# A change to a kernel

A Trainium2 kernel in Tile. Each change is traced through the code before it is run; then its result is given, and at the end why.

## The inputs

From the reference program:

~~~python
D_MODEL = 1024
BATCH = 1
SEQ = 1024
DEPTH = 2
HEAD_DIM = 64
NSA_HEADS = 4
NSA_KV_HEADS = 1
CMP_LEN = 32
CMP_STRIDE = 16
CMP_HIDDEN = 128
SEL_BLOCK = 64
SEL_TOP = 16
NSA_WINDOW = 512
MLA_HEADS = 4
MLA_Q_RANK = 256
MLA_KV_RANK = 128
MLA_NOPE = 64
MLA_ROPE = 32
MLA_V = 64
ROPE_THETA = 10000.0
SWA_HEADS = 8
SWA_KV_HEADS = 1
SWA_WINDOW = 128
REL_BUCKETS = 32
REL_MAX_DIST = 512
N_BIAS_HEADS = NSA_HEADS + SWA_HEADS
Q_BLOCK = 128
NORM_EPS = 1e-6
NEG = -1e30
BIG = 1e9
W_A = NSA_HEADS * HEAD_DIM
W_B = MLA_HEADS * MLA_V
W_C = SWA_HEADS * HEAD_DIM
D_MIX = W_A + W_B + W_C
A_Q = NSA_HEADS * HEAD_DIM
A_KV = 6 * NSA_KV_HEADS * HEAD_DIM
A_GATE = 3 * NSA_HEADS
B_CQ = MLA_Q_RANK
B_CKV = MLA_KV_RANK
B_KR = MLA_ROPE
C_Q = SWA_HEADS * HEAD_DIM
C_KV = 2 * SWA_KV_HEADS * HEAD_DIM
IN_SIZES = (A_Q, A_KV, A_GATE, B_CQ, B_CKV, B_KR, C_Q, C_KV, D_MIX)
D_IN = A_Q + A_KV + A_GATE + B_CQ + B_CKV + B_KR + C_Q + C_KV + D_MIX
_drawn_inputs = setup_inputs
def setup_inputs(seed: int = 0) -> dict:
    key = jax.random.key(seed)
    ks = jax.random.split(key, 14)
    f32 = jnp.float32
    def nrm(k, shape, scale):
        return jax.random.normal(k, shape, f32) * scale
    return {
        'x': nrm(ks[0], (BATCH, SEQ, D_MODEL), 1.0),
        'w_in': nrm(ks[1], (DEPTH, D_MODEL, D_IN), D_MODEL ** -0.5),
        'w_out': nrm(ks[2], (DEPTH, D_MIX, D_MODEL), D_MIX ** -0.5),
        'norm_pre': 1.0 + nrm(ks[3], (DEPTH, D_MODEL), 0.05),
        'norm_post': 1.0 + nrm(ks[4], (DEPTH, D_MODEL), 0.05),
        'cmp_pos': nrm(ks[5], (DEPTH, 2, CMP_LEN, HEAD_DIM), 0.1),
        'cmp_w1': nrm(ks[6], (DEPTH, 2, CMP_LEN * HEAD_DIM, CMP_HIDDEN), (CMP_LEN * HEAD_DIM) ** -0.5),
        'cmp_w2': nrm(ks[7], (DEPTH, 2, CMP_HIDDEN, HEAD_DIM), CMP_HIDDEN ** -0.5),
        'mla_q_norm': 1.0 + nrm(ks[8], (DEPTH, MLA_Q_RANK), 0.05),
        'mla_w_uq': nrm(ks[9], (DEPTH, MLA_Q_RANK, MLA_HEADS * (MLA_NOPE + MLA_ROPE)), MLA_Q_RANK ** -0.5),
        'mla_kv_norm': 1.0 + nrm(ks[10], (DEPTH, MLA_KV_RANK), 0.05),
        'mla_w_ukv': nrm(ks[11], (DEPTH, MLA_KV_RANK, MLA_HEADS * (MLA_NOPE + MLA_V)), MLA_KV_RANK ** -0.5),
        'swa_sinks': nrm(ks[12], (DEPTH, SWA_HEADS), 0.5),
        'rel_bias': nrm(ks[13], (N_BIAS_HEADS, REL_BUCKETS), 0.5),
    }
def setup_inputs(seed=0):
    import zlib
    import numpy as np
    out = dict(_drawn_inputs(seed))
    spreads = {}
    factors = {'mla_q_norm': 3.186, 'swa_sinks': 7.5}
    for name, (base, spread) in spreads.items():
        noise = np.random.default_rng([zlib.crc32(name.encode()), seed]).standard_normal(out[name].shape)
        drawn = base * np.exp(spread * noise) if base else spread * noise
        out[name] = __import__('jax').numpy.asarray(drawn.astype(out[name].dtype))
    for name, factor in factors.items():
        out[name] = (out[name] * factor).astype(out[name].dtype)
    return out
~~~

## The kernel

This version passes the check below.

~~~python
import math
from contextlib import ExitStack
import numpy as np
import concourse.bass as bass
import concourse.tile as tile
from concourse import mybir
from concourse._compat import with_exitstack
from concourse.masks import make_identity
F16 = mybir.dt.float16
F32 = mybir.dt.float32
AF = mybir.ActivationFunctionType
OP = mybir.AluOpType
T = 1024
D = 1024
DEPTH = 2
NT = T // 128
KT = D // 128
EPS = 1e-6
SW = 256.0
SQ = 16.0
SP = 256.0
SM = 16.0
SEVAC = SQ / SW
ALPHA = 0.125 / (SQ * SQ)
ALPHA_B = 96.0 ** -0.5 / (SQ * SQ)
OSCALE = 1.0 / (SP * SQ)
NC_CMP = T // 16 - 1
MASKED = -1e30 / ALPHA
L_A = 1151
L_W = 255
L_C = 383
L_M = 126
O_A = 0
O_W = O_A + L_A
O_C = O_W + L_W
O_M = O_C + L_C
L_ALL = O_M + 16 * L_M
def t5_bucket(dist):
    dist = np.maximum(dist, 0)
    large = 16 + (np.log(np.maximum(dist, 1).astype(np.float32) / np.float32(16))
                  / np.float32(math.log(512 / 16)) * np.float32(16)).astype(np.int32)
    return np.where(dist < 16, dist, np.minimum(large, 31))
def bucket_rows():
    d_a = 1023 - np.arange(L_A)
    d_w = 639 - np.arange(L_W)
    d_c = 255 - np.arange(L_C)
    b, m = np.meshgrid(np.arange(16), np.arange(L_M), indexing="ij")
    d_m = (16 * (63 - m) + b - 31).reshape(-1)
    rows = np.zeros((33, L_ALL), np.float32)
    col = 0
    for d, ok in ((d_a, d_a >= 0), (d_w, d_w < 512), (d_c, (d_c >= 0) & (d_c < 128)), (d_m, d_m >= 0)):
        r = np.where(ok, t5_bucket(d), 32)
        rows[r, col + np.arange(d.size)] = 1.0
        col += d.size
    return rows
def rope_rows():
    half = 16
    inv = np.float32(10000.0) ** (-np.arange(half, dtype=np.float32) / np.float32(half))
    ang = (np.arange(T, dtype=np.float32)[:, None] * inv[None, :]).astype(np.float32)
    c = np.cos(ang.astype(np.float64)).astype(np.float32).T * np.float32(SEVAC)
    s = np.sin(ang.astype(np.float64)).astype(np.float32).T * np.float32(SEVAC)
    r = np.stack([np.tile(np.concatenate([c, c]), (4, 1)), np.tile(np.concatenate([-s, s]), (4, 1))], axis=1)
    return r.reshape(128, 2, 2, 512).transpose(2, 0, 1, 3)
def causal_strip():
    p = np.arange(128)[:, None]
    c = np.arange(128)[None, :]
    return np.where(p - c >= 0, 0.0, -1e30 / ALPHA_B).astype(np.float32)
def row_mask():
    return (np.arange(128) >= 31).astype(np.float32).reshape(128, 1)
@with_exitstack
def trunk(ctx, tc, a, out):
    nc = tc.nc
    pool = ctx.enter_context(tc.tile_pool(name="sb", bufs=1))
    psum = ctx.enter_context(tc.tile_pool(name="ps", bufs=1, space=bass.MemoryType.PSUM))
    uid = [0]
    def sb(shape, dtype, tag, bufs=1):
        uid[0] += 1
        return pool.tile(shape, dtype, tag=tag, name=f"{tag}_{uid[0]}", bufs=bufs)
    def view(base, off, shape, dtype):
        size = math.prod(shape[1:])
        v = base[:shape[0], off:off + (size if dtype == F32 else size // 2)]
        if dtype != F32:
            v = v.bitcast(dtype)
        if len(shape) > 2:
            names = "abcd"[:len(shape) - 1]
            v = v.rearrange(f"p ({' '.join(names)}) -> p {' '.join(names)}", **dict(zip(names, shape[1:])))
        return v
    BUFS = {"S": 3, "T": 2, "O": 1, "J": 2}
    def ps(tag):
        uid[0] += 1
        return psum.tile([128, 512], F32, tag=tag, name=f"ps{tag}_{uid[0]}", bufs=BUFS[tag])
    def split(src, scale, hi, lo):
        nc.scalar.activation(hi, src, AF.Copy, scale=scale)
        nc.vector.scalar_tensor_tensor(lo, src, scale, hi, op0=OP.mult, op1=OP.subtract)
    def dma(o, i):
        nc.sync.dma_start(o, i)
    class Ring:
        def __init__(self, base, off, size, slot=1):
            self.base, self.off, self.size, self.slot, self.at, self.live = base, off, size, slot, 0, []
        def take(self, shape, dtype):
            n = math.prod(shape[1:])
            n = n if dtype == F32 else n // 2
            if self.at + n > self.size:
                self.at = 0
            assert all(b <= self.at or a >= self.at + n for a, b in self.live)
            self.live.append((self.at, self.at + n))
            at = self.off + self.at
            self.at += -(-n // self.slot) * self.slot
            return view(self.base, at, shape, dtype)
        def done(self):
            self.live.pop(0)
    arena = sb([128, 7168], F32, "arena")
    HL = ((0, 0), (0, 1), (1, 0))
    ident = sb([128, 128], F32, "ident")
    make_identity(nc, ident)
    half_neg = sb([128, 8], F32, "halfneg")
    nc.vector.memset(half_neg, -0.5)
    cstrip = sb([128, 128], F32, "cstrip")
    rmask = sb([128, 1], F32, "rmask")
    zero = sb([128, 1], F32, "zero")
    nc.vector.memset(zero, 0.0)
    rows_d = nc.dram_tensor("bias_rows", (12, L_ALL), F32, kind="Internal").ap()
    rep_a = nc.dram_tensor("bias_rows_a", (4, 128, O_C), F32, kind="Internal").ap()
    rep_c = nc.dram_tensor("bias_rows_c", (8, 128, L_C), F32, kind="Internal").ap()
    z_d = nc.dram_tensor("gate_rows", (T, D), F32, kind="Internal").ap()
    x1_d = nc.dram_tensor("x_mid", (T, D), F32, kind="Internal").ap()
    def turn_by_dma(o, i):
        nc.sync.dma_start_transpose(o, i)
    def rstd_of(dst, ss, scale, n):
        nc.vector.tensor_scalar(dst, ss, scale, EPS, op0=OP.mult, op1=OP.add)
        nc.gpsimd.tensor_tensor(dst, dst, half_neg[:, :n], op=OP.pow)
    def row_bc(src, l, n):
        return bass.AP(tensor=src.tensor, offset=src.offset + l * n, ap=[[0, 128], [1, n]])
    def rows_ap(h, off, ap):
        return bass.AP(tensor=rows_d.tensor, offset=rows_d.offset + h * L_ALL + off, ap=ap)
    def strip_ap(r, h, off, n):
        pitch = r.shape[2]
        return bass.AP(tensor=r.tensor, offset=r.offset + h * 128 * pitch + off + 127, ap=[[pitch - 1, 128], [1, n]])
    plan = []
    for l in range(DEPTH):
        plan += [(l, g, h) for g in (10, 0, 12, 13, 1, 11, 4, 5, 3, 2, 6, 7, 8, 9, 20, 21, 22, 23) for h in range(2)]
    loaded = {}
    pending = list(plan)
    SIZE = {10: 8 * 204, 11: 1536}
    def load_next():
        if not pending:
            return
        l, g, h = pending.pop(0)
        n = SIZE.get(g, 2048) // 2
        ws = sb([128, T], F32, "ringS", 3)
        if g < 10:
            src = a["w_in"][l, g]
        elif g == 10:
            src = a["w_v"][l]
        elif g == 11:
            src = a["w_up"][l]
        elif g < 20:
            src = a["cmp_w1"][l, g - 12]
        else:
            src = a["w_out"][l, :, (g - 20) * 2048:(g - 19) * 2048]
        dma(ws[:, :n], src[:, h * n:(h + 1) * n])
        loaded[l, g, h] = ws
    def split_half(l, g, h, hi, lo):
        n = SIZE.get(g, 2048) // 2
        ws = loaded.pop((l, g, h))
        split(ws[:, :n], SW, hi[:, h * n:(h + 1) * n], lo[:, h * n:(h + 1) * n])
    def split_into(l, g, hi, lo):
        for h in range(2):
            split_half(l, g, h, hi, lo)
            load_next()
    def bias_setup():
        relT = sb([33, 12], F32, "relT")
        nc.vector.memset(relT[32:33, :], MASKED)
        dma(relT[:32, :], a["relT"])
        nc.vector.tensor_scalar(relT[:32, :], relT[:32, :], 1.0 / ALPHA, None, op0=OP.mult)
        for c0 in range(0, L_ALL, 1024):
            n = min(1024, L_ALL - c0)
            oh = arena[:33, 2048 + c0 % 2048:2048 + c0 % 2048 + T]
            dma(oh[:, :n], a["buckets"][:, c0:c0 + n])
            rw = arena[:12, 4096 + c0 % 2048:4096 + c0 % 2048 + T]
            for s in range(0, n, 512):
                m = min(512, n - s)
                p = ps("S")
                nc.tensor.matmul(p[:12, :m], relT, oh[:, s:s + m], start=True, stop=True)
                nc.scalar.activation(rw[:, s:s + m], p[:12, :m], AF.Copy)
            dma(rows_d[:, c0:c0 + n], rw[:, :n])
        for h in range(4):
            dma(rep_a[h], rows_ap(h, 0, [[0, 128], [1, O_C]]))
        for h in range(8):
            dma(rep_c[h], rows_ap(4 + h, O_C, [[0, 128], [1, L_C]]))
    def normed(hT, xt, xn, gpre, t, hl=None):
        ss = sb([128, 1], F32, "ss", 3)
        nc.scalar.activation(xn, xt, AF.Square, accum_out=ss)
        rs = sb([128, 1], F32, "rs", 3)
        rstd_of(rs, ss, 1.0 / D, 1)
        nc.vector.scalar_tensor_tensor(xn, xt, rs, gpre, op0=OP.mult, op1=OP.mult)
        if hl is not None:
            split(xn, 1.0, hl[:, 0], hl[:, 1])
            for i in range(2):
                turn_by_dma(hT[:, i, :, t * 128:(t + 1) * 128], hl[:, i])
            return
        for h in range(2):
            p = ps("T")
            for k in range(4):
                c = (4 * h + k) * 128
                nc.tensor.transpose(p[:, k * 128:(k + 1) * 128], xn[:, c:c + 128], ident)
            split(p.rearrange("p (k t) -> p k t", k=4), 1.0, hT[:, 0, 4 * h:4 * h + 4, t * 128:(t + 1) * 128],
                  hT[:, 1, 4 * h:4 * h + 4, t * 128:(t + 1) * 128])
    def first_norm(hT):
        r = sb([128, 4128], F32, "R16")
        gpre = view(arena, 0, [128, D], F32)
        for t in range(NT):
            xt = view(r, 1024 * (t % 4), [128, D], F32)
            dma(xt, a["x"][t * 128:(t + 1) * 128, :])
            if t == 0:
                dma(gpre, row_bc(a["norm_pre"], 0, D))
            if t in (1, 2, 3):
                load_next()
            normed(hT, xt, sb([128, D], F32, ("x", "tmp")[t % 2]), gpre, t)
    class Layer:
        pass
    def project(L, wh, sub, c, p):
        w = wh.rearrange("p s (k c) -> p s k c", k=KT)
        for k in range(KT):
            for i, (x, y) in enumerate(HL):
                nc.tensor.matmul(p, w[:, x, k, sub * 128:(sub + 1) * 128], L.hT[:, y, k, c * 512:(c + 1) * 512],
                                 start=(k == 0 and i == 0), stop=(k == KT - 1 and i == 2))
    def by_token(L, wh, width, t, p):
        w = wh.rearrange("p s (k c) -> p s k c", k=KT)
        for k in range(KT):
            for i, (x, y) in enumerate(((0, 0), (1, 0), (0, 1))):
                nc.tensor.matmul(p, L.hT[:, y, k, t * 128:(t + 1) * 128], w[:, x, k, :width],
                                 start=(k == 0 and i == 0), stop=(k == KT - 1 and i == 2))
    def split_w(l, g, base=None):
        n = SIZE.get(g, 2048)
        wh = view(sb([128, 2048], F32, "W", 2) if base is None else base, 0, [128, 2, n], F16)
        split_into(l, g, wh[:, 0], wh[:, 1])
        return wh
    def parts_of(L, p, scale=SEVAC):
        L.ntmp += 1
        t = view(L.sz, 512 * (L.ntmp % 2), [128, 2, 512], F16)
        split(p, scale, t[:, 0], t[:, 1])
        return t
    def all_parts(L, p, c):
        if c == 0:
            L.npair += 1
            L.pair = view(L.sz if L.npair % 2 else sb([128, D], F32, "x"), 0, [128, 2, T], F16)
        cs = slice(c * 512, (c + 1) * 512)
        split(p, SEVAC, L.pair[:, 0, cs], L.pair[:, 1, cs])
        return L.pair if c else None
    def stack(L, p, dst, h, c):
        t = all_parts(L, p, c)
        if t is not None:
            dma(dst[0:64, h], t[:64, 0])
            dma(dst[64:128, h], t[:64, 1])
            dma(dst[64:128, h + 1], t[64:, 0])
            dma(dst[0:64, h + 1], t[64:, 1])
    def rope_table(c):
        t = view(sb([128, D], F32, "x"), 0, [128, 2, 512], F32)
        dma(t, a["rope"][c])
        return t
    def turned(u, us, v, vs, table):
        t = view(sb([128, D], F32, "tmp"), 0, [128, 2, 512], F32)[us]
        nc.vector.tensor_tensor(t[:, 0], u[us], table[us, 0], op=OP.mult)
        nc.vector.tensor_tensor(t[:, 1], v[vs], table[vs, 1], op=OP.mult)
        nc.vector.tensor_tensor(t[:, 0], t[:, 0], t[:, 1], op=OP.add)
        return t[:, 0]
    def latent_tile(L, p, n, xn):
        ss = sb([128, 1], F32, "ss", 3)
        nc.scalar.activation(xn, p, AF.Square, scale=1.0 / SW, accum_out=ss)
        rs = sb([128, 1], F32, "rs", 3)
        rstd_of(rs, ss, 1.0 / n, 1)
        nc.vector.tensor_scalar(xn, p, rs, 1.0 / SW, op0=OP.mult, op1=OP.mult)
    def gained(ps_, g, hi, lo):
        nc.scalar.activation(hi, ps_, AF.Copy, scale=g)
        nc.vector.scalar_tensor_tensor(lo, ps_, g, hi, op0=OP.mult, op1=OP.subtract)
    def compress(L, l, w0):
        xs = [view(L.r, 1040 * s, [128, 2, 16, 65], F16) for s in range(2)]
        pe = sb([128, 2, 16], F32, "pe")
        dma(pe, a["cmp_pos"][l])
        for s in range(2):
            split(pe[:, s], SQ, xs[s][:, 0, :, 64], xs[s][:, 1, :, 64])
        for c in range(2):
            p = ps("J")
            project(L, w0, 1, c, p)
            for s in range(2):
                v = p[64 * s:64 * s + 64].rearrange("p (c j o) -> p o j c", j=8, o=2)
                for o in range(2):
                    dst = xs[s][64 * o:64 * o + 64, :, :8, 32 * c:32 * c + 32]
                    split(v[:, o], SEVAC, dst[:, 0], dst[:, 1])
        return xs
    def compress_hidden(L, l, xs):
        hid = L.hid = sb([128, 2, 64], F32, "hid")
        nc.vector.memset(hid, 0.0)
        hb = sb([128, 2], F32, "hb")
        w2 = L.w2 = sb([128, 192], F32, "w2")
        dma(w2, a["cmp_w2"][l])
        for s in range(2):
            nc.vector.tensor_copy(xs[s][:, :, 8:, 0:64], xs[s][:, :, :8, 1:65])
            w1 = split_w(l, 12 + s, arena[:, 2048 * (s + 1):2048 * (s + 2)])
            p = ps("J")
            for j in range(16):
                for i, (x, y) in enumerate(HL):
                    nc.tensor.matmul(p[:, :65], w1[:, x, j * 128:(j + 1) * 128], xs[s][:, y, j, :],
                                     start=(j == 0 and i == 0), stop=(j == 15 and i == 2))
            nc.vector.tensor_scalar(hb[:, s:s + 1], p[:, 64:65], 1.0 / (SW * SQ), None, op0=OP.mult)
            nc.scalar.activation(hid[:, s, :NC_CMP], p[:, :NC_CMP], AF.Silu, bias=hb[:, s:s + 1], scale=1.0 / (SW * SQ))
    def compressed(L):
        hid, w2 = L.hid, L.w2
        L.KM = sb([128, 2, 64], F16, "KM")
        L.VM = sb([128, 2, 2, 64], F16, "VM")
        nc.vector.memset(L.VM, 0.0)
        p = ps("T")
        nc.tensor.matmul(p[:, :64], w2[:, :128], hid[:, 0], start=True, stop=True)
        split(p[:, :64], SQ, L.KM[:, 0], L.KM[:, 1])
        for half in range(2):
            nc.tensor.matmul(p[64 * half:64 * half + 64, 128:192], hid[:, 1], w2[:, 128:], start=True, stop=True)
        for half in range(2):
            r = slice(64 * half, 64 * half + 64)
            split(p[r, 128:192], SQ, L.VM[r, half, 0], L.VM[r, half, 1])
    def first(L, l, wv):
        L.ntmp = L.npair = 0
        L.sz = sb([128, D], F32, "sz", 2)
        r = L.r = sb([128, 4128], F32, "R16")
        L.ckv = view(r, 0, [128, 2, T], F16)
        L.nrm = view(r, 1024, [128, 2, 2, 512], F16)
        L.up = view(r, 2080, [128, 2, 1536], F16)
        L.xn = [view(r, 3616 + 256 * i, [128, 256], F32) for i in range(2)]
        L.V = sb([128, 2, NT, 192], F16, "V")
        L.G = sb([128, NT, 12], F32, "G")
        for t in range(NT):
            p = ps("J")
            by_token(L, wv, 204, t, p[:, :204])
            split(p[:, :192], SEVAC, L.V[:, 0, t], L.V[:, 1, t])
            nc.vector.tensor_copy(L.G[:, t], p[:, 192:204])
        w0 = split_w(l, 0)
        xs = compress(L, l, w0)
        L.KA = sb([128, 2, 2, T], F16, "KA")
        for c in range(2):
            cs = slice(c * 512, (c + 1) * 512)
            p = ps("J")
            project(L, w0, 0, c, p)
            t = all_parts(L, p, c)
        for w in range(2):
            for half in range(2):
                dma(L.KA[half * 64:half * 64 + 64, w], t[w * 64:w * 64 + 64])
        compress_hidden(L, l, xs)
        nc.scalar.activation(L.G, L.G, AF.Sigmoid, scale=1.0 / SW)
        for h in range(4):
            nc.vector.tensor_mul(L.G[:, 0, 3 * h:3 * h + 1], L.G[:, 0, 3 * h:3 * h + 1], rmask)
        L.stC = view(arena, 0, [128, 8, 256], F32)
        for h in range(8):
            dma(L.stC[:, h], strip_ap(rep_c, h, 0, 256))
        L.nsink = sb([128, 8], F32, "nsink")
        dma(L.nsink, row_bc(a["sinks"], l, 8))
        nc.vector.tensor_scalar(L.nsink, L.nsink, -1.0, None, op0=OP.mult)
        L.gcols = sb([128, 3], F32, "gcols")
        dma(L.gcols, a["lat_norm"][l])
        L.w1 = split_w(l, 1)
        L.KC = sb([128, 2, T], F16, "KC")
        L.KB = sb([96, 4, 2, T], F16, "KB")
        for c in range(2):
            cs = slice(c * 512, (c + 1) * 512)
            table = rope_table(c)
            p = ps("J")
            project(L, L.w1, 0, c, p)
            split(p[:64], SEVAC, L.KC[:64, 0, cs], L.KC[:64, 1, cs])
            v = turned(p, slice(64, 96), p, slice(96, 128), table)
            split(v, 1.0, L.KB[64:96, 0, 0, cs], L.KB[64:96, 0, 1, cs])
        dma(L.KC[64:], L.KC[:64])
        for h in range(1, 4):
            dma(L.KB[64:96, h], L.KB[64:96, 0])
        split_into(l, 11, L.up[:, 0], L.up[:, 1])
        w4 = split_w(l, 4)
        L.QC = sb([128, 8, T], F16, "QC")
        for s in range(2):
            for c in range(2):
                p = ps("J")
                project(L, w4, s, c, p)
                stack(L, p, L.QC, 2 * s, c)
            if s == 0:
                compressed(L)
    def second(L, l):
        up = L.up
        w1 = L.w1.rearrange("p s (k c) -> p s k c", k=KT)[:, :, :, 128:]
        for c in range(2):
            pt = ps("T")
            for t in range(4):
                p = ps("J")
                tok = slice((4 * c + t) * 128, (4 * c + t + 1) * 128)
                for k in range(KT):
                    for i, (x, y) in enumerate(((0, 0), (1, 0), (0, 1))):
                        nc.tensor.matmul(p[:, :128], L.hT[:, y, k, tok], w1[:, x, k],
                                         start=(k == 0 and i == 0), stop=(k == KT - 1 and i == 2))
                xn = L.xn[t % 2][:, :128]
                latent_tile(L, p[:, :128], 128, xn)
                nc.tensor.transpose(pt[:, t * 128:(t + 1) * 128], xn, ident)
                yield 1.4
            cs = slice(c * 512, (c + 1) * 512)
            gained(pt, L.gcols[:, 2:3], L.ckv[:, 0, cs], L.ckv[:, 1, cs])
        w5 = split_w(l, 5)
        for s in range(2):
            for c in range(2):
                p = ps("J")
                project(L, w5, s, c, p)
                stack(L, p, L.QC, 4 + 2 * s, c)
                yield 5.2
        for i in range(2):
            for c in range(2):
                cs = slice(c * 512, (c + 1) * 512)
                p = ps("J")
                for k, (x, y) in enumerate(HL):
                    nc.tensor.matmul(p, up[:, x, 1024 + i * 128:1024 + (i + 1) * 128], L.ckv[:, y, cs],
                                     start=(k == 0), stop=(k == 2))
                t = all_parts(L, p, c)
                yield 0.7
            for w in range(2):
                dma(L.KB[:64, 2 * i + w], t[w * 64:w * 64 + 64])
        L.VB = sb([128, 2, NT, 256], F16, "VB")
        for t in range(NT):
            p = ps("J")
            for k, (x, y) in enumerate(HL):
                nc.tensor.matmul(p[:, :256], L.ckv[:, y, t * 128:(t + 1) * 128], up[:, x, 1280:1536],
                                 start=(k == 0), stop=(k == 2))
            split(p[:, :256], SEVAC, L.VB[:, 0, t], L.VB[:, 1, t])
            yield 0.4
        w3 = split_w(l, 3)
        L.QB = sb([96, 4, 2, T], F16, "QB")
        nrm = L.nrm
        for c in range(2):
            cs = slice(c * 512, (c + 1) * 512)
            for t in range(4):
                p = ps("J")
                by_token(L, w3, 256, 4 * c + t, p[:, :256])
                latent_tile(L, p[:, :256], 256, L.xn[t % 2])
                pt = ps("T")
                for k in range(2):
                    nc.tensor.transpose(pt[:, k * 128:(k + 1) * 128], L.xn[t % 2][:, k * 128:(k + 1) * 128], ident)
                for k in range(2):
                    gained(pt[:, k * 128:(k + 1) * 128], L.gcols[:, k:k + 1],
                           nrm[:, 0, k, t * 128:(t + 1) * 128], nrm[:, 1, k, t * 128:(t + 1) * 128])
                yield 2.8
            def group(g):
                p = ps("J")
                for k in range(2):
                    for i, (x, y) in enumerate(HL):
                        nc.tensor.matmul(p, up[:, x, k * 512 + g * 128:k * 512 + (g + 1) * 128], nrm[:, y, k],
                                         start=(k == 0 and i == 0), stop=(k == 1 and i == 2))
                return p
            for g in range(2):
                t = parts_of(L, group(g))
                for w in range(2):
                    dma(L.QB[:64, 2 * g + w, :, cs], t[w * 64:w * 64 + 64])
                yield 1.3
            table = rope_table(c)
            t = parts_of(L, turned(group(2), slice(0, 128), group(3), slice(0, 128), table), 1.0)
            for h in range(4):
                dma(L.QB[64:96, h, :, cs], t[32 * h:32 * h + 32])
            yield 2.6
        w2 = split_w(l, 2)
        L.QA = sb([128, 4, T], F16, "QA")
        for s in range(2):
            for c in range(2):
                p = ps("J")
                project(L, w2, s, c, p)
                stack(L, p, L.QA, 2 * s, c)
                yield 5.2
    def gate_path(L, l):
        zs = sb([128, D], F32, "sz", 2)
        w = split_w(l, 6)
        for g in range(6, 10):
            nxt = split_w(l, g + 1) if g < 9 else None
            for t in range(NT if g < 9 else 2):
                gate_columns(L, w, g, t, zs)
                yield 2.6
            w, L.wz = nxt, w
        L.zs = zs
    def gate_columns(L, w, g, t, zs):
        q = t // 2
        zt = view(zs, q % 2 * 512, [128, 2, 256], F32)
        p = ps("J")
        by_token(L, w, 256, t, p[:, :256])
        nc.scalar.activation(zt[:, t % 2], p[:, :256], AF.Copy, scale=1.0 / SW)
        if t % 2:
            dma(z_d[q * 256:(q + 1) * 256, (g - 6) * 256:(g - 5) * 256].rearrange("(t p) c -> p t c", p=128), zt)
    def ttr(o, i0, i1, alpha, init, acc):
        nc.vector.tensor_tensor_reduce(o, i0, i1, -alpha, init, OP.add, OP.min, acc)
    def expo(b, mx, sm):
        nc.scalar.activation(b, b, AF.Exp, bias=mx, scale=-1.0, accum_out=sm)
    BIGF = 3.0e38
    def own(q, h, n, qt):
        return q[:, h:h + n, qt * 128:(qt + 1) * 128].bitcast(F32)
    class Unit:
        def __init__(self, L, kind, qt, h, group, last, rings):
            self.rings = rings
            self.by_dma = len(rings) > 2 and qt >= BY_DMA[kind]
            self.L, self.kind, self.qt, self.h, self.group, self.last = L, kind, qt, h, group, last
            nk = 128 * (qt + 1)
            self.weight = {"slc": nk, "win": min(nk, 640), "cmp": 200, "swa": min(2 * nk, 512), "mla": nk}[kind] + 200
        def score(u):
            L, qt, kind, g = u.L, u.qt, u.kind, u.group
            if "mx" not in g:
                g["mx"] = sb([128, 8], F32, "mx", 4)
                g["sm"] = sb([128, 6], F32, "sm", 4)
            mx, sm = g["mx"], g["sm"]
            qs = slice(qt * 128, (qt + 1) * 128)
            u.pv = []
            if kind == "cmp":
                if "cm" not in g["tile"]:
                    cm = g["tile"]["cm"] = view(L.r, 3072 + 256 * (qt % 2), [128, 4, 64], F32)
                    for i in range(8):
                        dma(cm[i * 16:(i + 1) * 16, :, :NC_CMP],
                            rows_ap(0, O_M + 63 - 8 * qt - i, [[L_M, 16], [L_ALL, 4], [1, NC_CMP]]))
                cm = g["tile"]["cm"]
                b = u.b = u.rings[0].take([128, 128], F32)
                p = ps("S")
                for j in range(2):
                    h = u.h + j
                    r = slice(j * 64, j * 64 + 64)
                    for s in range(2):
                        nc.tensor.matmul(p[:, r], L.QA[:, h, qs], L.KM[:, s], start=(s == 0), stop=(s == 1))
                    ttr(b[:, r], p[:, r], cm[:, h], ALPHA, BIGF, mx[:, 3 * j:3 * j + 1])
                    expo(b[:, r], mx[:, 3 * j:3 * j + 1], sm[:, 3 * j:3 * j + 1])
                    u.pv.append((0, 3 * j, L.VM[:, j]))
                return
            if kind == "swa":
                k0 = max(0, qt - 1)
                nk = 128 * (qt + 1 - k0)
                p = ps("S")
                b = u.b = u.rings[0].take([128, 2 * nk], F32)
                for j in range(2):
                    h = u.h + j
                    col = h % 4
                    r = slice(j * nk, j * nk + nk)
                    for s in range(2):
                        nc.tensor.matmul(p[:, r], L.QC[:, h, qs], L.KC[:, s, k0 * 128:k0 * 128 + nk],
                                         start=(s == 0), stop=(s == 1))
                    ttr(b[:, r], p[:, r], L.stC[:, h, 256 - nk:], ALPHA, L.nsink[:, h:h + 1], mx[:, col:col + 1])
                    expo(b[:, r], mx[:, col:col + 1], sm[:, col:col + 1])
                    for i in range(nk // 128):
                        u.pv.append((len(u.pv), col, L.V[:, :, k0 + i, 128:192]))
                return
            h = u.h
            runs = [(max(0, qt - 3), qt + 1)]
            if qt > 3:
                runs.append((0 if kind != "win" else qt - 4, qt - 3))
            if kind == "mla":
                alpha, col, mid = ALPHA_B, h, 4 + h
                pairs = [(L.QB[:, h, x, qs], L.KB[:, h, y]) for x, y in HL]
            else:
                w = 0 if kind == "slc" else 1
                alpha, col, mid = ALPHA, 3 * (h % 2) + 1 + w, 6 + h % 2
                pairs = [(L.QA[:, h, qs], L.KA[:, w, s]) for s in range(2)]
            todo = []
            c = 0
            b = u.b = u.rings[0].take([128, sum(128 * (k1 - k0) for k0, k1 in runs)], F32)
            for k0, k1 in runs:
                n = 128 * (k1 - k0)
                p = ps("S")
                for i, (q, k) in enumerate(pairs):
                    nc.tensor.matmul(p[:, :n], q, k[:, k0 * 128:k1 * 128], start=(i == 0), stop=(i == len(pairs) - 1))
                if kind == "mla":
                    f = n if k1 <= qt else n - 128
                    cut = [(0, f, zero.to_broadcast([128, f]))] * (f > 0)
                    cut += [(f, 128, cstrip)] * (f < n)
                elif k1 > qt:
                    cut = [(0, n, L.stA[:, h, 768 - n:])]
                elif kind == "win":
                    cut = [(0, 128, L.stA[:, h, :128])]
                else:
                    f = n - 128
                    cut = [(0, f, L.stA[:, h, 128:129].to_broadcast([128, f]))] * (f > 0)
                    cut += [(f, 128, L.stA[:, h, 128:256])]
                for o, m, strip in cut:
                    todo.append((c + o, m, p[:, o:o + m], strip))
                for k in range(k0, k1):
                    v = L.VB[:, :, k, h * 64:(h + 1) * 64] if kind == "mla" else L.V[:, :, k, w * 64:(w + 1) * 64]
                    u.pv.append((len(u.pv), col, v))
                c += n
            init = BIGF
            for i, (o, m, src, strip) in enumerate(todo):
                acc = mx[:, col:col + 1] if i == len(todo) - 1 else mx[:, mid:mid + 1]
                ttr(b[:, o:o + m], src, strip, alpha, init, acc)
                init = acc
            expo(b[:, :c], mx[:, col:col + 1], sm[:, col:col + 1])
        def turn(u):
            n = u.b.shape[1] // 128
            u.pt = u.rings[1].take([128, 2, n, 128], F16)
            if u.by_dma:
                hl = view(u.rings[2](u), 0, [128, 2, 128 * n], F16)
                split(u.b, SP, hl[:, 0], hl[:, 1])
                turn_by_dma(u.pt.rearrange("p s k q -> p (s k) q"), hl.rearrange("p s k -> p (s k)"))
                u.rings[0].done()
                return
            for g in range(0, n, 4):
                m = min(4, n - g)
                p = ps("T")
                for i in range(m):
                    nc.tensor.transpose(p[:, i * 128:(i + 1) * 128], u.b[:, (g + i) * 128:(g + i + 1) * 128], ident)
                split(p[:, :m * 128].rearrange("p (k t) -> p k t", k=m), SP, u.pt[:, 0, g:g + m], u.pt[:, 1, g:g + m])
            u.rings[0].done()
        def values(u):
            g = u.group
            if "O" not in g:
                g["O"] = ps("O")
            last = {key: n for n, (_, key, _) in enumerate(u.pv)}
            seen = set()
            for n, (i, key, v) in enumerate(u.pv):
                for j, (x, y) in enumerate(HL):
                    nc.tensor.matmul(g["O"][:, key * 64:(key + 1) * 64], u.pt[:, x, i, :], v[:, y],
                                     start=(key not in seen and j == 0), stop=(last[key] == n and j == 2))
                seen.add(key)
            u.rings[1].done()
            if u.last:
                getattr(u, "end_" + u.last)()
        def end_swa(u):
            L, g = u.L, u.group
            h0 = u.h // 4 * 4
            sm, mx = g["sm"][:, :4], g["mx"][:, :4]
            e = sb([128, 4], F32, "es", 2)
            nc.vector.tensor_sub(e, mx, L.nsink[:, h0:h0 + 4])
            nc.scalar.activation(e, e, AF.Exp)
            nc.vector.tensor_add(sm, sm, e)
            rc = sb([128, 6], F32, "rc", 3)
            nc.vector.reciprocal(rc[:, :4], sm)
            nc.vector.tensor_scalar(rc[:, :4], rc[:, :4], OSCALE, None, op0=OP.mult)
            nc.vector.tensor_tensor(own(L.QC, h0, 4, u.qt), g["O"][:, :256].rearrange("p (k d) -> p k d", d=64),
                                    rc[:, :4].unsqueeze(2).to_broadcast([128, 4, 64]), op=OP.mult)
        def end_win(u):
            L, g = u.L, u.group
            h0 = u.h // 2 * 2
            rc = sb([128, 6], F32, "rc", 3)
            nc.vector.reciprocal(rc, g["sm"])
            nc.vector.scalar_tensor_tensor(rc, rc, OSCALE, L.G[:, u.qt, 3 * h0:3 * h0 + 6], op0=OP.mult, op1=OP.mult)
            t = sb([128, D], F32, "tmp")[:, :384]
            tv = t.rearrange("p (h b d) -> p h b d", h=2, b=3)
            nc.vector.tensor_tensor(t.rearrange("p (k d) -> p k d", d=64),
                                    g["O"][:, :384].rearrange("p (k d) -> p k d", d=64),
                                    rc.unsqueeze(2).to_broadcast([128, 6, 64]), op=OP.mult)
            nc.gpsimd.tensor_tensor(tv[:, :, 0], tv[:, :, 0], tv[:, :, 1], op=OP.add)
            nc.gpsimd.tensor_tensor(own(L.QA, h0, 2, u.qt), tv[:, :, 0], tv[:, :, 2], op=OP.add)
        def end_mla(u):
            L, g, qt = u.L, u.group, u.qt
            sz = g["sz"]
            rc = sb([128, 6], F32, "rc", 3)
            nc.vector.reciprocal(rc[:, :4], g["sm"][:, :4])
            nc.vector.tensor_scalar(rc[:, :4], rc[:, :4], OSCALE, None, op0=OP.mult)
            for h in range(4):
                s = sz[:, 256 + h * 64:256 + (h + 1) * 64]
                nc.vector.scalar_tensor_tensor(s, g["O"][:, h * 64:(h + 1) * 64], rc[:, h:h + 1], s,
                                               op0=OP.mult, op1=OP.mult)
    BY_DMA = {"cmp": NT, "slc": 3, "win": 3, "swa": 1, "mla": 0}
    def run(units, filler, total, lag_t, lag_v):
        whole = sum(u.weight for u in units) or 1
        done = spent = 0.0
        more = True
        n = len(units)
        for i in range(n + lag_v):
            if i < n:
                units[i].score()
                done += units[i].weight
            if 0 <= i - lag_t < n:
                units[i - lag_t].turn()
            if 0 <= i - lag_v < n:
                units[i - lag_v].values()
            while more and spent < total * done / whole:
                w = next(filler, None)
                more = w is not None
                spent += w or 0
        for _ in filler:
            pass
    def swa_units(L):
        r = []
        part = sb([128, D], F32, "sz", 2)
        def hl(u):
            return part[:, 256 * (u.h % 4):256 * (u.h % 4) + 512]
        rings = Ring(arena, 2048, 2560), Ring(arena, 4608, 2560), hl
        for hg in (0, 4):
            for qt in range(NT):
                g = {}
                r.append(Unit(L, "swa", qt, hg, g, None, rings))
                r.append(Unit(L, "swa", qt, hg + 2, g, "swa", rings))
        return r
    def nsa_units(L):
        r = []
        part = sb([128, D], F32, "sz", 2)
        part2 = sb([128, D], F32, "KC")
        def hl(u):
            return part if u.kind == "slc" else part2
        rings = Ring(arena, 0, 3584), Ring(arena, 3584, 3584), hl
        for qt in range(NT):
            tile = {}
            for h in (0, 2):
                g = {"tile": tile}
                r.append(Unit(L, "cmp", qt, h, g, None, rings))
                for j in range(2):
                    r.append(Unit(L, "slc", qt, h + j, g, None, rings))
                    r.append(Unit(L, "win", qt, h + j, g, "win" if j else None, rings))
        return r
    def third(L, l):
        L.r = sb([128, 4128], F32, "R16")
        L.stA = view(L.r, 0, [128, 4, 768], F32)
        for i in range(2):
            nc.vector.memset(view(L.r, 3072 + 256 * i, [128, 4, 64], F32)[:, :, 63:], MASKED)
        for h in range(4):
            dma(L.stA[:, h, :128], strip_ap(rep_a, h, O_W, 128))
            dma(L.stA[:, h, 128:], strip_ap(rep_a, h, O_A + 384, 640))
    AHEAD = 2
    ZDONE = NT - 3
    def last_phase(L, l, x_src, x_dst):
        mts = [view(arena, 1024, [128, 2, KT, 128], F16), sb([128, 2, KT, 128], F16, "V")]
        hT = None
        if l + 1 < DEPTH:
            gpre = view(arena, 0, [128, D], F32)
            dma(gpre, row_bc(a["norm_pre"], l + 1, D))
        r = sb([128, 4128], F32, "R16")
        wo = [view(r, 2048 * i, [128, 2, 2, D], F16) for i in range(2)]
        gpost = sb([128, D], F32, "KC")
        dma(gpost, row_bc(a["norm_post"], l, D))
        def weights():
            halves = [(l, 20 + i, h) for i in range(4) for h in range(2)] + [(l + 1, 10, h) for h in range(2)]
            for n, (li, g, h) in enumerate(halves):
                if li == l:
                    if n == 2 * len(wo):
                        wo.append(view(sb([128, 2048], F32, "W", 2), 0, [128, 2, 2, D], F16))
                    w = wo[g - 20].rearrange("p s k c -> p s (k c)")
                elif li < DEPTH:
                    if h == 0:
                        nxt["wv"] = view(sb([128, 2048], F32, "KA"), 0, [128, 2, SIZE[10]], F16)
                    w = nxt["wv"]
                if li < DEPTH:
                    split_half(li, g, h, w[:, 0], w[:, 1])
                if n in (5, 8):
                    nxt["hl", n == 8] = view(sb([128, T], F32, "ringS", 3), 0, [128, 2, D], F16)
                else:
                    load_next()
                yield
        nxt = {}
        rings = Ring(arena, 2048, 3072, T), Ring(arena, 5120, 2048, T)
        turn_at, values_at = 1, 2
        if l + 1 == DEPTH:
            turn_at, values_at = 1, 4
            rings = rings[0], Ring(arena, 5120, 2048)
        tiles = [{} for _ in range(NT)]
        units = []
        def room(qt):
            if l + 1 < DEPTH or qt < 2:
                return rings
            if "room" not in nxt:
                spare = sb([128, 8192], F32, "HT")
                def hl(u):
                    return spare[:, 4096 + 2048 * (u.h % 2):]
                nxt["room"] = Ring(spare, 0, 4096, T), hl
            return (rings[0],) + nxt["room"]
        n = 4 * NT
        def gate(qt):
            sz = tiles[qt]["sz"] = sb([128, D], F32, "sz", 2)
            dma(sz, z_d[qt * 128:(qt + 1) * 128, :])
            nc.scalar.activation(sz, sz, AF.Silu)
            for c, q, h in ((0, L.QA, 4), (512, L.QC, 8)):
                s = sz[:, c:c + 64 * h].rearrange("p (k d) -> p k d", d=64)
                nc.gpsimd.tensor_tensor(s, s, own(q, 0, h, qt), op=OP.mult)
        def mixed(qt):
            g = tiles[qt]
            hl = nxt["hl", 0]
            split(g["sz"], SM, hl[:, 0], hl[:, 1])
            g["mt"] = mts[qt % 2]
            turn_by_dma(g["mt"].rearrange("p s k q -> p (s k) q"), hl.rearrange("p s k -> p (s k)"))
        def product(qt, q):
            g = tiles[qt]
            h = q // 2
            cs = slice(h * 512, (h + 1) * 512)
            if q == 0:
                g["y"] = sb([128, D], F32, "tmp")
                g["ss"] = sb([128, 2], F32, "ssy", 3)
                g["x"] = sb([128, D], F32, "x")
                dma(g["x"], x_src[qt * 128:(qt + 1) * 128, :])
            if q % 2 == 0:
                g["p"] = ps("J")
            p = g["p"]
            for k in range(4 * (q % 2), 4 * (q % 2) + 4):
                for i, (x, w) in enumerate(HL):
                    nc.tensor.matmul(p, g["mt"][:, x, k], wo[k // 2][:, w, k % 2, cs],
                                     start=(k == 0 and i == 0), stop=(k == KT - 1 and i == 2))
            if q % 2:
                y = g["y"][:, cs]
                nc.vector.tensor_tensor(y, p, gpost[:, cs], op=OP.mult)
                nc.scalar.activation(p, p, AF.Square, scale=D ** -0.5, accum_out=g["ss"][:, h:h + 1])
        def outcome(qt):
            g = tiles[qt]
            xt, y, ss = g["x"], g["y"], g["ss"]
            rs = sb([128, 1], F32, "rs", 3)
            nc.vector.tensor_scalar(rs, ss[:, 0:1], ss[:, 1:2], EPS * (SM * SW) ** 2, op0=OP.add, op1=OP.add)
            nc.gpsimd.tensor_tensor(rs, rs, half_neg[:, :1], op=OP.pow)
            nc.vector.scalar_tensor_tensor(xt, y, rs, xt, op0=OP.mult, op1=OP.add)
            dma(x_dst[qt * 128:(qt + 1) * 128, :], xt)
            if hT is not None:
                normed(hT, xt, y, gpre, qt, nxt["hl", 1])
        prep = weights()
        gate(0)
        for i in range(n + values_at + AHEAD + 5):
            if i < n:
                if i % 4 == 0:
                    qt = i // 4
                    units += [Unit(L, "mla", qt, h, tiles[qt], "mla" if h == 3 else None, room(qt)) for h in range(4)]
                units[i].score()
            if 0 <= i - turn_at < n:
                units[i - turn_at].turn()
            if 0 <= i - values_at < n:
                units[i - values_at].values()
            if i + 2 < NT:
                gate_columns(L, L.wz, 9, i + 2, L.zs)
            if i == ZDONE and l + 1 < DEPTH:
                hT = sb([128, 2, KT, T], F16, "HT")
            if i % 4 == 2 and i // 4 + 1 < NT:
                gate(i // 4 + 1)
            next(prep, None)
            if i in (0, 6):
                next(prep, None)
            t, j = divmod(i - values_at - 3, 4)
            if j == 0 and 0 <= t < NT:
                mixed(t)
            t, j = divmod(i - values_at - 3 - AHEAD, 4)
            if 0 <= t < NT:
                product(t, j)
            if j == 0 and 0 < t <= NT:
                outcome(t - 1)
        for _ in range(2):
            load_next()
        return hT, nxt.get("wv")
    hT = sb([128, 2, KT, T], F16, "HT")
    first_norm(hT)
    dma(cstrip, a["causal"])
    dma(rmask, a["row_mask"])
    bias_setup()
    wv = view(sb([128, 2048], F32, "KA"), 0, [128, 2, SIZE[10]], F16)
    split_into(0, 10, wv[:, 0], wv[:, 1])
    for l in range(DEPTH):
        L = Layer()
        L.hT = hT
        first(L, l, wv)
        run(swa_units(L), second(L, l), 80.0, 2, 4)
        third(L, l)
        run(nsa_units(L), gate_path(L, l), 75.0, 2, 4)
        hT, wv = last_phase(L, l, a["x"] if l == 0 else x1_d, x1_d if l < DEPTH - 1 else out)
def lay_out(inp):
    f = {k: np.asarray(v) for k, v in inp.items()}
    w = f["w_in"]
    o = np.cumsum([0, 256, 384, 12, 256, 128, 32, 512, 128, 1024])
    aq, akv, ag, bcq, bckv, bkr, cq, ckv, z = [np.arange(o[i], o[i + 1]) for i in range(9)]
    kv = [akv[64 * i:64 * i + 64] for i in range(6)]
    swap = np.concatenate([bkr[16:], bkr[:16]])
    groups = [np.concatenate([kv[2], kv[4], kv[0], kv[1]]),
              np.concatenate([ckv[:64], bkr, swap, bckv]),
              aq, bcq, cq[:256], cq[256:], z[:256], z[256:512], z[512:768], z[768:]]
    cols = np.stack(groups)
    def by_partition(m):
        n = m.shape[-1]
        return np.ascontiguousarray(m.reshape(DEPTH, KT, 128, n).transpose(0, 2, 1, 3).reshape(DEPTH, 128, KT * n))
    d = {"x": f["x"].reshape(T, D)}
    d["w_in"] = np.stack([by_partition(w[:, :, c]) for c in cols], axis=1)
    d["w_v"] = by_partition(w[:, :, np.concatenate([kv[3], kv[5], ckv[64:], ag])])
    d["w_out"] = by_partition(f["w_out"])
    uq = f["mla_w_uq"].reshape(DEPTH, 256, 4, 96)
    uq = np.concatenate([uq[..., :64].reshape(DEPTH, 256, 256), uq[..., 64:].reshape(DEPTH, 256, 128),
                         np.roll(uq[..., 64:], 16, axis=-1).reshape(DEPTH, 256, 128)], axis=-1).reshape(DEPTH, 2, 128, 512)
    uq = uq.transpose(0, 2, 1, 3).reshape(DEPTH, 128, 1024)
    ukv = f["mla_w_ukv"].reshape(DEPTH, 128, 4, 128)
    d["w_up"] = np.concatenate([uq, ukv[..., :64].reshape(DEPTH, 128, 256),
                                ukv[..., 64:].reshape(DEPTH, 128, 256)], axis=-1)
    d["lat_norm"] = np.concatenate([f["mla_q_norm"].reshape(DEPTH, 2, 128), f["mla_kv_norm"].reshape(DEPTH, 1, 128)],
                                   axis=1).transpose(0, 2, 1)
    d["cmp_w1"] = f["cmp_w1"].reshape(DEPTH, 2, 16, 128, 128).transpose(0, 1, 3, 2, 4).reshape(DEPTH, 2, 128, 2048)
    w2 = f["cmp_w2"]
    d["cmp_w2"] = np.concatenate([w2[:, 0], w2[:, 0], w2[:, 1]], axis=-1)
    d["cmp_pos"] = f["cmp_pos"].reshape(DEPTH, 2, 16, 128).transpose(0, 3, 1, 2)
    d["norm_pre"] = f["norm_pre"]
    d["norm_post"] = f["norm_post"]
    d["sinks"] = f["swa_sinks"]
    d["relT"] = f["rel_bias"].T
    d["buckets"] = bucket_rows()
    d["rope"] = rope_rows()
    d["causal"] = causal_strip()
    d["row_mask"] = row_mask()
    return {k: np.ascontiguousarray(v) for k, v in d.items()}
_INS = ['x', 'w_in', 'w_out', 'norm_pre', 'norm_post', 'cmp_pos', 'cmp_w1', 'cmp_w2', 'mla_q_norm', 'mla_w_uq',
        'mla_kv_norm', 'mla_w_ukv', 'swa_sinks', 'rel_bias']
_OUTS = [((1, 1024, 1024), 'float32')]
def kernel(**inputs):
    import concourse.bacc as _bacc
    from concourse.bass_utils import run_bass_kernel_spmd as _run
    nc = _bacc.Bacc("TRN2", target_bir_lowering=False, num_devices=1)
    arrays, aps = {}, {}
    for name, v in lay_out({k: inputs[k] for k in _INS}).items():
        arrays[f"in_{name}_dram"] = v
        aps[name] = nc.dram_tensor(f"in_{name}_dram", v.shape, mybir.dt.from_np(v.dtype), kind="ExternalInput").ap()
    out = nc.dram_tensor("out_0_dram", _OUTS[0][0], F32, kind="ExternalOutput").ap()
    with tile.TileContext(nc) as tc:
        trunk(tc, aps, out.rearrange("b t d -> (b t) d"))
    r = _run(nc, [arrays], core_ids=[0])
    return r.results[0]["out_0_dram"]
~~~

## The check

Each version is built for the chip and then run in the instruction-level simulator with its race detector on. The run must end, and the outputs must be finite and agree with the reference within bounds. A version can fail by a data race, a semaphore race, a deadlock, NaN or inf, wrong values, a read of memory that it has not written, or a refusal by the build. The simulator fills memory that was never written with NaN and refuses most reads of bytes that still belong to an earlier tile. Tile gives a tile its slot at its first write; tiles of one tag take their slots in the order in which the code first writes them, while other ready work may be reordered; a deadlock over slots is found when the kernel is built.

## Change 1, to the kernel above

~~~diff
--- before.py
+++ after.py
@@ -383,27 +383,34 @@
     def second(L, l):
         up = L.up
         w1 = L.w1.rearrange("p s (k c) -> p s k c", k=KT)[:, :, :, 128:]
-        for c in range(2):
-            pt = ps("T")
-            for t in range(4):
-                p = ps("J")
-                tok = slice((4 * c + t) * 128, (4 * c + t + 1) * 128)
-                for k in range(KT):
-                    for i, (x, y) in enumerate(((0, 0), (1, 0), (0, 1))):
-                        nc.tensor.matmul(p[:, :128], L.hT[:, y, k, tok], w1[:, x, k],
-                                         start=(k == 0 and i == 0), stop=(k == KT - 1 and i == 2))
-                xn = L.xn[t % 2][:, :128]
-                latent_tile(L, p[:, :128], 128, xn)
-                nc.tensor.transpose(pt[:, t * 128:(t + 1) * 128], xn, ident)
-                yield 1.4
-            cs = slice(c * 512, (c + 1) * 512)
-            gained(pt, L.gcols[:, 2:3], L.ckv[:, 0, cs], L.ckv[:, 1, cs])
+        held = {}
+        def latent_turn(t):
+            if t % 4 == 0:
+                held["pt"] = ps("T")
+            pt = held["pt"]
+            nc.tensor.transpose(pt[:, t % 4 * 128:(t % 4 + 1) * 128], L.xn[t % 2][:, :128], ident)
+            if t % 4 == 3:
+                cs = slice(t // 4 * 512, (t // 4 + 1) * 512)
+                gained(pt, L.gcols[:, 2:3], L.ckv[:, 0, cs], L.ckv[:, 1, cs])
+        for t in range(NT):
+            p = ps("J")
+            tok = slice(t * 128, (t + 1) * 128)
+            for k in range(KT):
+                for i, (x, y) in enumerate(((0, 0), (1, 0), (0, 1))):
+                    nc.tensor.matmul(p[:, :128], L.hT[:, y, k, tok], w1[:, x, k],
+                                     start=(k == 0 and i == 0), stop=(k == KT - 1 and i == 2))
+            latent_tile(L, p[:, :128], 128, L.xn[t % 2][:, :128])
+            if t:
+                latent_turn(t - 1)
+            yield 1.4
         w5 = split_w(l, 5)
         for s in range(2):
             for c in range(2):
                 p = ps("J")
                 project(L, w5, s, c, p)
                 stack(L, p, L.QC, 4 + 2 * s, c)
+                if s == 0 and c == 0:
+                    latent_turn(NT - 1)
                 yield 5.2
         for i in range(2):
             for c in range(2):
@@ -427,26 +434,22 @@
         w3 = split_w(l, 3)
         L.QB = sb([96, 4, 2, T], F16, "QB")
         nrm = L.nrm
-        for c in range(2):
+        def query_turn(t):
+            pt = ps("T")
+            ts = slice(t % 4 * 128, (t % 4 + 1) * 128)
+            for k in range(2):
+                nc.tensor.transpose(pt[:, k * 128:(k + 1) * 128], L.xn[t % 2][:, k * 128:(k + 1) * 128], ident)
+            for k in range(2):
+                gained(pt[:, k * 128:(k + 1) * 128], L.gcols[:, k:k + 1], nrm[:, 0, k, ts], nrm[:, 1, k, ts])
+        def group(g):
+            p = ps("J")
+            for k in range(2):
+                for i, (x, y) in enumerate(HL):
+                    nc.tensor.matmul(p, up[:, x, k * 512 + g * 128:k * 512 + (g + 1) * 128], nrm[:, y, k],
+                                     start=(k == 0 and i == 0), stop=(k == 1 and i == 2))
+            return p
+        def queries(c):
             cs = slice(c * 512, (c + 1) * 512)
-            for t in range(4):
-                p = ps("J")
-                by_token(L, w3, 256, 4 * c + t, p[:, :256])
-                latent_tile(L, p[:, :256], 256, L.xn[t % 2])
-                pt = ps("T")
-                for k in range(2):
-                    nc.tensor.transpose(pt[:, k * 128:(k + 1) * 128], L.xn[t % 2][:, k * 128:(k + 1) * 128], ident)
-                for k in range(2):
-                    gained(pt[:, k * 128:(k + 1) * 128], L.gcols[:, k:k + 1],
-                           nrm[:, 0, k, t * 128:(t + 1) * 128], nrm[:, 1, k, t * 128:(t + 1) * 128])
-                yield 2.8
-            def group(g):
-                p = ps("J")
-                for k in range(2):
-                    for i, (x, y) in enumerate(HL):
-                        nc.tensor.matmul(p, up[:, x, k * 512 + g * 128:k * 512 + (g + 1) * 128], nrm[:, y, k],
-                                         start=(k == 0 and i == 0), stop=(k == 1 and i == 2))
-                return p
             for g in range(2):
                 t = parts_of(L, group(g))
                 for w in range(2):
@@ -457,6 +460,15 @@
             for h in range(4):
                 dma(L.QB[64:96, h, :, cs], t[32 * h:32 * h + 32])
             yield 2.6
+        for t in range(NT):
+            p = ps("J")
+            by_token(L, w3, 256, t, p[:, :256])
+            latent_tile(L, p[:, :256], 256, L.xn[t % 2])
+            if t:
+                query_turn(t - 1)
+            yield 2.8
+            if t == 4:
+                yield from queries(0)
         w2 = split_w(l, 2)
         L.QA = sb([128, 4, T], F16, "QA")
         for s in range(2):
@@ -464,7 +476,11 @@
                 p = ps("J")
                 project(L, w2, s, c, p)
                 stack(L, p, L.QA, 2 * s, c)
+                if s == 0 and c == 0:
+                    query_turn(NT - 1)
                 yield 5.2
+                if s == 0 and c == 0:
+                    yield from queries(1)
     def gate_path(L, l):
         zs = sb([128, D], F32, "sz", 2)
         w = split_w(l, 6)
@@ -638,7 +654,8 @@
                                     g["O"][:, :384].rearrange("p (k d) -> p k d", d=64),
                                     rc.unsqueeze(2).to_broadcast([128, 6, 64]), op=OP.mult)
             nc.gpsimd.tensor_tensor(tv[:, :, 0], tv[:, :, 0], tv[:, :, 1], op=OP.add)
-            nc.gpsimd.tensor_tensor(own(L.QA, h0, 2, u.qt), tv[:, :, 0], tv[:, :, 2], op=OP.add)
+            for j in range(2):
+                nc.gpsimd.tensor_tensor(own(L.QA, h0 + j, 1, u.qt), tv[:, j:j + 1, 0], tv[:, j:j + 1, 2], op=OP.add)
         def end_mla(u):
             L, g, qt = u.L, u.group, u.qt
             sz = g["sz"]
~~~

### Trace

1. The hunks in order.
- Hunk 1: the kv-latent loop of `second` becomes one loop over t = 0..7. The transpose and `gained` move into `latent_turn(t - 1)`, and `latent_turn(7)` comes after the first `stack` of `w5`. It touches `L.xn[0..1]`, PSUM tags T (2 slots) and J (2 slots), and `L.ckv`.
- Hunk 2: the q-latent body becomes `query_turn`, `group` and `queries(c)`. It touches `L.xn`, `nrm`, tags T and J, `L.sz`, `L.QB`, and SBUF tags x and tmp.
- Hunk 3: a loop over t = 0..7 with `query_turn(t - 1)`, and `queries(0)` after t == 4.
- Hunk 4: `query_turn(7)` and `queries(1)` come after the first `stack` of `w2`. They share `L.sz` and tag x with `all_parts`.
- Hunk 5: the last GpSimd add of `end_win` becomes two, one per head, into `L.QA`.

2. `L.xn` in hunk 1. Is `xn[(t-1) % 2]` overwritten before its late transpose?
- t=0 writes xn[0], with no turn.
- t=1 writes xn[1], and turn(0) reads xn[0].
- t=2 writes xn[0], whose reader was traced in trip 1. turn(1) reads xn[1].
- t=7 writes xn[1], and turn(6) reads xn[0].
- turn(7) reads xn[1] after `split_w(l, 5)`, `project` and `stack`. These write tag W, ringS, J, `L.pair` and QC, and none is a view of `L.r`.

The xn views are words 3616..4128 of `L.r`, above `up` (2080..3616). The kernel has no explicit semaphore, so the dependencies follow trace order, and each read precedes the next write of its half.

3. `L.ckv`. `gained` for columns 0:512 runs in turn(3), at trip 4. For 512:1024 it runs in turn(7). The first reader is `L.ckv[:, y, cs]` in the `for i in range(2)` loop, which comes after the whole `w5` loop. Both halves are written by then. `pt` columns 0..511 are all written by turns 4c..4c+3 before `gained` reads them.

4. Tag T and the held tile. Can the longer life of `held["pt"]` exhaust the two slots? The other users during this `run` are `swa` turns with `by_dma` false, which means qt = 0 only (`BY_DMA["swa"] = 1`). These are units 0, 1, 16 and 17. Each has n = 2, takes one T tile, and splits it at once.

The weights are 456 for qt 0 and 712 otherwise, with whole = 2·(912 + 14·712) = 21760. The target is 80·done/21760.
- i=0: target 1.68, trips 0 and 1. The first `pt` is written.
- i=1: target 3.35, trip 2.
- i=2: unit 0 turns in the second slot. Target 5.97, trips 3 and 4. The first `pt` is read out.
- i=3: unit 1 turns. Target 8.59, trips 5 and 6. The second `pt` is written.
- i=4: target 11.21, trip 7 (spent 11.2), then the first `w5` chunk with turn(7).

At most one held tile and one short tile are live. The PSUM total stays at 3+2+1+2 = 8 banks. The four transposes into one bank do not accumulate. The Trainium skill's "PSUM — Partial Sum Buffer" states that a first matmul clears bits and leaves data alone.

5. Tag J. `p` of trip t is read by `latent_tile` before the turn, with no new long holder. `turned(group(2), …, group(3), …)` takes both slots. At t == 4 the trip's `p` has only `latent_tile` as reader, traced earlier. In hunk 4, `p` of (s=0, c=0) is read only by the `split` in `all_parts`. Both slots free up without waiting on later code.

6. `nrm`, which holds only 512 tokens. Is chunk 0 overwritten before `queries(0)` reads it?
- Trips 1..4 call query_turn(0..3), writing ts = 0, 128, 256, 384.
- `queries(0)` follows trip 4, and its four `group` calls read all of `nrm[:, y, k]`.
- Trip 5 calls query_turn(4), which rewrites ts = 0 after those reads.
- Trips 6 and 7 give turns 5 and 6. query_turn(7) precedes `queries(1)`.

For xn: trip 4 writes xn[0] and `queries(0)` leaves it alone, so query_turn(4) reads token tile 4. xn[1] of trip 7 survives `split_w(l, 2)`, `project` and `stack`. `by_token(L, w3, 256, t, …)` equals the old `4 * c + t`. Inside `queries`, `t` is local to that generator, so the outer `t == 4` test is unaffected.

7. `queries(1)` between c = 0 and c = 1 of `stack`. `L.pair` lives across both c. It is `L.sz` when `npair` is odd and a new tag-x tile when even. `queries` writes `L.sz` through `parts_of` and takes tag x through `rope_table`. Does either hit the half-filled pair?

Counting `npair`, which is reset to 0 in `first`:
- the KA pair is 1
- `w4` gives 2 and 3
- `w5` gives 4 and 5
- the `up` loop gives 6 and 7
- `w2` s=0 gives 8, s=1 gives 9

So the open pair is number 8, even: `sb([128, D], F32, "x")`. `L.sz` is therefore free, and `parts_of` corrupts nothing. Tag x is the remaining conflict.

8. Tag x has `bufs=1`, the default of `sb`. The trace order is:
- a. (s=0, c=0): `split` writes `L.pair[:, :, 0:512]`, so tile X1 takes the only slot.
- b. `queries(1)`: `rope_table(1)` allocates X2 under tag x, and `dma(t, a["rope"][c])` is its first write. It needs X1 released.
- c. `turned` reads X2, with `group(2)` and `group(3)` in both J slots.
- d. (s=0, c=1): `p = ps("J")`, `project`, the `split` into `L.pair[:, :, 512:1024]`, then four DMAs that read X1 into QA.

X1 is released only after d. The `p` of d is the next J tile after group(2) and group(3), so it needs one of those released. Their readers are `tensor_tensor(t[:, 0], u[us], table[us, 0])` and the line for `v`, and both read X2. The cycle is: X2 waits on X1, X1 waits on `p` of d, `p` waits on a J slot, and the J slot waits on X2. J tiles are first written in code order, so `p` cannot overtake the groups. Reordering cannot break it, and it arises already in layer 0.

In `queries(0)` the same `rope_table` is harmless. The last x tile, pair 6, had both halves and its DMAs traced earlier.

9. Hunk 5. `own(L.QA, h0 + j, 1, qt)` is [128,1,128] f16, bitcast to [128,1,64] f32. `tv[:, j:j+1, 0]` is [128,1,64]. All operands are in SBUF, which GpSimd may use. The neighbour is the add into `tv[:, :, 0]`. Each core reads the partitions it wrote itself, so the cross-core warning of the Trainium skill's "GPSIMD Engine Reference" does not apply. The two writes cover different heads and give the old values.

10. Weighing. Steps 2–6 and 9 close, SBUF tags are unchanged, and `L.sz` is spared by the parity of `npair`. The fault of step 8 holds on every schedule and is a cycle over slots of tags x and J. Such a cycle is found when the kernel is built, before any value could go wrong. The forecast is a deadlock.

Verdict before the run: it deadlocks (chance of passing: 4 in 100).

### Result

The version deadlocked.

~~~text
DeadlockException: Deadlock detected!
Tile VM_895_8400 (needed by I-8401, InstMemset from kernel.py::312) is waiting for a slot of tag 'VM' of pool 'sb' (bufs=1); all of that tag's slots are held by VM_117_991.
Tile W_353_3035 (needed by I-3036, InstActivation from kernel.py::93) is waiting for a slot of tag 'W' of pool 'sb' (bufs=2); all of that tag's slots are held by W_304_2589, W_350_3026.
Tile x_323_2747 (needed by I-2748, InstDMACopy from kernel.py::96) is waiting for a slot of tag 'x' of pool 'sb' (bufs=1); all of that tag's slots are held by x_309_2624.
Tile ringS_354_3038 (needed by I-3039, InstDMACopy from kernel.py::96) is waiting for a slot of tag 'ringS' of pool 'sb' (bufs=3); all of that tag's slots are held by ringS_306_2596, ringS_351_3029, ringS_352_3033.
Tile psJ_331_2800 (needed by I-2801, InstMatmult from kernel.py::226) is waiting for a slot of tag 'J' of pool 'ps' (bufs=2); all of that tag's slots are held by psJ_324_2749, psJ_325_2756.
If the tiles on a line above must be live at the same time, raise bufs= for their tag or give some of them another tag.
  line 915, in kernel: with tile.TileContext(nc) as tc:
~~~

## Trying a fix

Step 8 found this fault: `x_323` is X2, held up by `x_309` (X1), and `psJ_331` is the `p` of d, held up by `psJ_324` and `psJ_325`. A repair must run `queries(1)` while no tag-x pair is open.

~~~diff
--- before.py
+++ after.py
@@ -480,5 +480,5 @@
                     query_turn(NT - 1)
                 yield 5.2
-                if s == 0 and c == 0:
+                if s == 0 and c == 1:
                     yield from queries(1)
     def gate_path(L, l):
~~~

After (s=0, c=1), both halves of pair 8 and its four DMAs are traced, so `rope_table(1)` waits only on earlier work. `query_turn(7)` still precedes `queries(1)`. Pair 9, which lies in `L.sz`, opens only afterwards, so `parts_of` meets no open pair. No slot count or space total changes. The remaining risk is a fault the deadlock hid, such as in the two-way GpSimd add; the steps on the latents and that add make it small. Chance of passing: 92 in 100.

The patched version passed the check.

The run confirms that the slot cycle is gone and that the whole change passes in the simulator; the patched version was not run on a chip. The patch cures the fault. It gives up only `queries(1)` starting between the pair's halves: it now follows the c=1 chunk, and the late turns stay. The try's "must" is too strong: storage outside tag x for the `rope_table` tile would also break the cycle. A new tag for it would need 4 KiB more per partition, which does not fit as the code stands: its tags already take about 206 KiB of the roughly 208 KiB that the Trainium skill's "SBUF — State Buffer" gives as usable. No hunk was tested alone.

## Why change 1 failed

The deciding rule comes from the check's text: a tile gets its slot at its first write, and tiles of one tag are first written in code order. A `bufs=1` tile filled over two trips therefore admits no other tile of its tag until its last reader is done. Before the change, `queries(1)`'s work ended before `w2`'s first pair opened, so its `rope_table` tile waited only on earlier code.

On a chip. The build stops while the instructions are being ordered, so no program exists and nothing reaches a chip.

The trace in hindsight. Steps 7 and 8 decided it, and both hold. In step 4 the list of other users of tag T in this `run` leaves out `query_turn`, which also takes `ps("T")`; those tiles are traced after `latent_turn(NT - 1)` has read out the held tile, so the step's conclusion stands. Step 5's "Both slots free up without waiting on later code" is false for the failing version: the tiles of `group(2)` and `group(3)` in `queries(1)` wait on the table, and so on the c=1 chunk, as step 8 shows. Step 10 is therefore wrong to count step 5 among those that close.

The deadlocked build tested no values. The patched version differs only in where `queries(1)` stands, so its pass supports, in the simulator, the late turns, the `nrm` reuse, the held T tile and the split GpSimd add, taken together.

To carry over. When a block is moved between the two halves of a tile that is filled across loop trips, check whether the block allocates that tile's tag with no spare slot. Then check whether the second half needs a slot or a result that the moved block gives up only after it gets that tag.
